# A change to a kernel

A Trainium2 kernel in Tile. Each change is traced through the code before it is run; then its result is given, and at the end why.

## The inputs

From the reference program:

~~~python
D_MODEL = 1024
BATCH = 1
SEQ = 1024
DEPTH = 1
HEAD_DIM = 64
SSM_WIDTH = 3 * D_MODEL // 8
FFT_WIDTH = D_MODEL // 4
ATT_WIDTH = D_MODEL - SSM_WIDTH - FFT_WIDTH
SSM_GROUP = 16
SSM_GROUPS = SSM_WIDTH // SSM_GROUP
SSM_STATE = 64
FFT_HEADS = FFT_WIDTH // HEAD_DIM
N_Q_HEADS = ATT_WIDTH // HEAD_DIM
N_KV_HEADS = 2
GQA_GROUP = N_Q_HEADS // N_KV_HEADS
KV_WIDTH = N_KV_HEADS * HEAD_DIM
IN_WIDTH = SSM_WIDTH + FFT_WIDTH + ATT_WIDTH + 2 * KV_WIDTH
WINDOW = 128
BLOCK = 128
KV_SPAN = 3 * BLOCK
D_FF = ((8 * D_MODEL // 3 + 255) // 256) * 256
DT_MIN = 1e-3
DT_MAX = 1e-1
RMS_EPS = 1e-6
NEG_INF = -1e30
N_ATT_HEADS = 8
ATT_HEAD_DIM = 64
ATT_WIDTH_2 = N_ATT_HEADS * ATT_HEAD_DIM
KV_LATENT = 128
IDX_HEADS = 4
IDX_DIM = 64
TOPK_MAX = 256
Q_BLOCK = 128
N_MLP_GROUPS = 8
MLP_GROUP_DIM = 64
MLP_WIDTH = N_MLP_GROUPS * MLP_GROUP_DIM
CHUNK = 128
MIX_WIDTH = ATT_WIDTH_2 + MLP_WIDTH
D_FF_2 = 2816
DEEPNORM_ALPHA = float((2 * DEPTH) ** 0.25)
LN_EPS = 1e-5
def setup_inputs(seed=0):
    out = dict(first_inputs(seed))
    for name, value in second_inputs(seed + 1).items():
        if name != "x":
            out[name + "_2"] = value
    return out
def setup_inputs(seed=0):
    import zlib
    import numpy as np
    out = dict(_drawn_inputs(seed))
    spreads = {}
    factors = {'lam_re': 6.665, 'kv_norm_g_2': 2.704}
    for name, (base, spread) in spreads.items():
        noise = np.random.default_rng([zlib.crc32(name.encode()), seed]).standard_normal(out[name].shape)
        drawn = base * np.exp(spread * noise) if base else spread * noise
        out[name] = __import__('jax').numpy.asarray(drawn.astype(out[name].dtype))
    for name, factor in factors.items():
        out[name] = (out[name] * factor).astype(out[name].dtype)
    return out
~~~

## The kernel

This version passes the check below. Parts that the changes do not touch are left out, as marked.

~~~python
from contextlib import ExitStack, contextmanager
from functools import partial
import numpy as np
import concourse.bass as bass
import concourse.tile as tile
from concourse import mybir
F32 = mybir.dt.float32
F32R = mybir.dt.float32r
I32 = mybir.dt.int32
AF = mybir.ActivationFunctionType
OP = mybir.AluOpType
AX = mybir.AxisListType.X
S = 1024
D = 1024
KT = 8
NF = 22
FF = 2816
ALPHA = float(2.0 ** 0.25)
LN_EPS = 1e-5
RMS_EPS = 1e-6
LAG = 2
TOPK_ORDER = [7, 3, 2, 6, 5, 4]
SPARSE_ORDER = [0, 1, 2, 3, 7, 4, 5, 6]
class Kern:
    def __init__(self, tc, A, C, out, ctx):
# ... lines 26 to 28 left out
        self.cst = ctx.enter_context(tc.tile_pool(name="cst", bufs=1))
        self.xt = ctx.enter_context(tc.tile_pool(name="xt", bufs=1))
        self.accp = ctx.enter_context(tc.tile_pool(name="accp", bufs=1))
        self.dram = ctx.enter_context(tc.tile_pool(name="dram", bufs=1, space=bass.MemoryType.DRAM))
        self.psA = ctx.enter_context(tc.tile_pool(name="psA", bufs=2, space=bass.MemoryType.PSUM))
        self.psB = ctx.enter_context(tc.tile_pool(name="psB", bufs=4, space=bass.MemoryType.PSUM))
        self.xh = self.xt.tile([128, KT, S], F32R, name="xh")
        self.xl = self.xt.tile([128, KT, S], F32R, name="xl")
        self.acc = self.accp.tile([128, 8, 1024], F32, name="acc")
        self.ident = self.cst.tile([128, 128], F32, name="ident")
        self.nc.sync.dma_start(out=self.ident, in_=C["ident"])
    @contextmanager
    def weights(self, raws, parts):
        with self.tc.tile_pool(name=f"wp{len(self.slots['raw'])}", bufs=1, reuse_waits="tile", side="right") as wp:
            had = {k: list(v) for k, v in self.slots.items()}
            for k, n in (("raw", raws), ("wh", parts), ("wl", parts)):
                self.slots[k] = [(wp, n)] * n + had[k]
            yield
            self.slots = had
    def slot(self, kind, shape, dt):
        s = self.slots[kind]
        s.append(s.pop(0))
        return s[-1][0].tile(list(shape), dt, name=kind, tag=kind, bufs=s[-1][1])
    def bankA(self, shape, dt=F32):
        return self.psA.tile(shape, dt, name="bA", tag="bA")
    def bankB(self, shape, dt=F32):
        return self.psB.tile(shape, dt, name="bB", tag="bB")
    def copy(self, out, in_, scale=None):
        if scale is None:
            self.nc.scalar.activation(out=out, in_=in_, func=AF.Copy)
        else:
            self.nc.scalar.activation(out=out, in_=in_, func=AF.Copy, scale=scale)
    def tt(self, out, a, b, op):
        self.nc.vector.tensor_tensor(out=out, in0=a, in1=b, op=op)
    def ts(self, out, a, s1, op0, s2=None, op1=None):
        if op1 is None:
            self.nc.vector.tensor_scalar(out=out, in0=a, scalar1=s1, scalar2=None, op0=op0)
        else:
            self.nc.vector.tensor_scalar(out=out, in0=a, scalar1=s1, scalar2=s2, op0=op0, op1=op1)
    def stt(self, out, a, s, b, op0, op1):
        self.nc.vector.scalar_tensor_tensor(out=out, in0=a, scalar=s, in1=b, op0=op0, op1=op1)
    def split(self, hi, lo, src):
        self.copy(hi, src)
        self.tt(lo, src, hi.bitcast(F32), OP.subtract)
    def mm3(self, out, wh, wl, xh, xl, start, stop):
        mm = self.nc.tensor.matmul
        mm(out, lhsT=wh, rhs=xh, start=start, stop=False)
        mm(out, lhsT=wh, rhs=xl, start=False, stop=False)
        mm(out, lhsT=wl, rhs=xh, start=False, stop=stop)
    def acc_tile(self, t, n=None):
        a = self.acc[:, t, :]
        return a if n is None else a.rearrange("p (n d) -> p n d", n=n)
    def raw(self, shape):
        return self.slot("raw", shape, F32)
    def load_cols(self, w, c0, n=256, eng=None):
        r = self.raw([128, KT, n])
        (eng or self.nc.sync).dma_start(out=r, in_=w[:, c0:c0 + n].rearrange("(k p) c -> p k c", p=128))
        return r
    def load_rows(self, w, r0, n=2):
        r = self.raw([128, n, 1024])
        self.nc.sync.dma_start(out=r, in_=w[r0:r0 + n * 128, :].rearrange("(k p) c -> p k c", p=128))
        return r
    def wsplit(self, src, shape):
        h, l = self.parts(shape)
        with self.tc.high_priority():
            self.split(h, l, src)
        return h, l
    def part(self, i, shape, dt=F32):
        return self.slot(("wh", "wl")[i], shape, dt)
    def parts(self, shape):
        return self.part(0, shape, F32R), self.part(1, shape, F32R)
    def rsqrt(self, pool, v, n, tag, y=None):
        if y is None:
            y = pool.tile([128, n], F32, name="rs_y", tag=tag + "y", bufs=2)
        t = pool.tile([128, n], F32, name="rs_t", tag=tag + "t", bufs=2)
        self.ts(t.bitcast(I32), v.bitcast(I32), 1, OP.logical_shift_right)
        self.ts(y.bitcast(I32), t.bitcast(I32), -1.0, OP.mult, float(0x5f3759df), OP.add)
        z = pool.tile([128, n], F32, name="rs_z", tag=tag + "z", bufs=2)
# ... lines 107 to 116 left out
    def down(self, gs, ws, first, after, tiles=range(8)):
# ... lines 118 to 135 left out
    def flush(self, t):
        while self.later and self.later[0][0] <= t:
            self.later.pop(0)[1]()
    def ffn(self, up, loads, w2, first, after, cut, early=None):
        def w2s(rd):
            return [self.wsplit(rd[:, j, :], [128, 1024]) for j in range(2)]
# ... lines 142 to 173 left out
    def gparts(self, pool):
        return (pool.tile([128, S], F32R, name="gh", tag="gh", bufs=3),
                pool.tile([128, S], F32R, name="gl", tag="gl", bufs=3))
    def hf(self, pool):
        return pool.tile([128, 2, 256], F32, name="hf", tag="hf", bufs=2)
    def t4(self, pool, bufs):
        return pool.tile([128, 1024], F32, name="t4", tag="t4", bufs=bufs)
    def swiglu(self, w1, w3, w2, ln, last, spill=None, early=None):
        tc, nc = self.tc, self.nc
        xh, xl = self.xh, self.xl
        with tc.tile_pool(name="ff", bufs=1, reuse_waits="tile") as pool:
# ... lines 185 to 208 left out
    def ln_rows(self, ln, scale=1.0):
        rows = self.raw([128, 2, 1024])
        for i in range(2):
            self.nc.gpsimd.dma_start(out=rows[:, i, :], in_=self.A[ln[i]].to_broadcast([128, 1024]))
        if scale != 1.0:
            self.copy(rows, rows, scale=scale)
        return rows[:, 0, :], rows[:, 1, :]
    def ln_apply(self, out, t, g, b, stats):
        z = self.acc[:, t, :]
        self.stt(out, z, stats[0][:, t, 0:1], g, OP.subtract, OP.mult)
        self.stt(out, out, stats[1][:, t:t + 1], b, OP.mult, OP.add)
    def ln_tail(self, pool, ln, eps, last, bufs=5):
        nc, acc = self.nc, self.acc
        gb = []
        mv = self.cst.tile([128, 8, 2], F32, name="mv", tag="mv", bufs=2)
        rstd = self.cst.tile([128, 8], F32, name="rstd", tag="rstd", bufs=2)
        self.stats = (mv, rstd)
        def after(t):
            st = pool.tile([128, 2, 6], F32, name="bst", tag="bst", bufs=2)
# ... lines 228 to 234 left out
            v = pool.tile([128, 2], F32, name="lnv", tag="lnv", bufs=2)
# ... lines 236 to 251 left out
    def vectors(self, parts, eng, pool):
        m = sum(k for _, k in parts)
        name = parts[0][0]
        cols = self.cst.tile([128, m], F32, name="cols_" + name)
        rows = pool.tile([m, 128], F32, name="rows_" + name)
# ... lines 257 to 264 left out
    def small_vectors(self):
        self.ones = self.cst.tile([128, 128], F32, name="ones")
        self.nc.vector.memset(self.ones, 1.0)
        self.col_at = {}
        self.vectors([("c", 8), ("g_pre_mix", 8), ("b_ada", 48)], self.nc.sync, self.cst)
    def col(self, name, k, n=1):
        return self.col_at[name][:, k:k + n]
    def mod_load(self, j, k, r, n=2, eng=None):
        (eng or self.nc.gpsimd).dma_start(out=r, in_=self.A["w_ada"][0, k * 128:(k + n) * 128, j * 1024:(j + 1) * 1024]
                               .rearrange("(k p) c -> p k c", p=128))
    def mod_add(self, a, r, k, eng=None):
        for i in range(r.shape[1]):
            cc = self.col("c", k + i)
            if eng:
                o = r[:, i, :] if k + i else a
                eng.tensor_tensor(out=o, in0=r[:, i, :], in1=cc.to_broadcast([128, 1024]), op=OP.mult)
                if k + i:
                    eng.tensor_tensor(out=a, in0=a, in1=o, op=OP.add)
            elif k + i == 0:
                self.ts(a, r[:, i, :], cc, OP.mult)
            else:
                self.stt(a, r[:, i, :], cc, a, OP.mult, OP.add)
    def mod_sum(self, j, out, a):
        ps = self.bankB([128, 8])
        for m in range(8):
            self.nc.tensor.matmul(ps[:, m:m + 1], lhsT=a[:, m * 128:(m + 1) * 128], rhs=self.ones[:, 0:1],
                                  start=True, stop=True)
        self.tt(out, ps, self.col("b_ada", 8 * j, 8), OP.add)
    def mod_steps(self, j, a, tile, eng=None, adder=None):
        for k in range(0, KT, 2):
            r = tile()
            self.mod_load(j, k, r, 2, eng or self.nc.sync)
            self.mod_add(a, r, k, adder)
            yield
    def mod_first(self, sh, sc, pool, room):
# ... lines 300 to 308 left out
        for k in range(0, 4, 2):
            r1.append(pool.tile([128, 2, 1024], F32, name="wa", tag="wa", bufs=2))
            self.mod_load(1, k, r1[-1])
        for k in range(4, KT):
            r1.append((room + [pool.tile([128, 1024], F32, name="wa7")])[k - 4][:, None, :])
# ... lines 314 to 317 left out
        cb = pool.tile([128, 8, 128], F32, name="modc")
# ... lines 319 to 339 left out
    def mod_row(self, g, gain, pool, name):
        self.tt(g, g, self.col(gain, 0, 8), OP.mult)
        ps = self.bankB([8, 128])
        self.nc.tensor.transpose(ps, g, self.ident)
        r = pool.tile([8, 128], F32, name="mrow", tag="mrow", bufs=2)
        self.copy(r, ps)
        d = self.dram.tile([1, 1024], F32, name=name)
        self.nc.gpsimd.dma_start(out=d.rearrange("o (r p) -> (o r) p", p=128), in_=r)
        return d
    def to_xt(self, xs, pair, xh, xl, pool, scale=None, bias=None, n=KT, at=0):
        nc = self.nc
        tk = slice(pair * 256, pair * 256 + 256)
# ... lines 352 to 366 left out
    def sumsq(self, out, x, junk):
        self.nc.scalar.activation(out=junk, in_=x, func=AF.Square, accum_out=out)
    def ssm_params(self, pool, tp):
        nc, A, tc = self.nc, self.A, self.tc
        tt, ts, stt = self.tt, self.ts, self.stt
        N = 24
        self.Bb = pool.tile([128, 2, N, 16], F32, name="Bb")
        self.PC = pool.tile([128, 2, N, 9], F32, name="PC")
        self.PB = pool.tile([128, 2, N, 8], F32, name="PB")
        self.Ta = pool.tile([128, 2, N, 16], F32, name="Ta")
        self.Tb = pool.tile([128, 2, N, 8], F32, name="Tb")
        self.rho = pool.tile([128, N], F32, name="rho")
        self.Ct = pool.tile([128, 3, 12, 16], F32, name="Ct")
        self.dsk = pool.tile([32, 12, 16], F32, name="dsk")
        n_t = [0]
        def tmp(dt=F32, shape=(128, N)):
            n_t[0] += 1
            return tp.tile(list(shape), dt, name=f"sp{n_t[0]}")
# ... lines 385 to 407 left out
        if True:
# ... lines 409 to 418 left out
            MAGIC = 12582912.0
# ... lines 420 to 476 left out
            PW = tmp(shape=(128, 2, N, 9))
# ... lines 478 to 482 left out
            def cmul(o, a, b, u, v):
                tt(u, a, b[0], OP.mult)
                tt(v, a[:, ::-1], b[1], OP.mult)
                tt(o[:, 0], u[:, 0], v[:, 0], OP.subtract)
                tt(o[:, 1], u[:, 1], v[:, 1], OP.add)
            def grow(T, at, m, b):
                cmul(T[:, :, :, at + m:at + 2 * m], T[:, :, :, at:at + m],
                     tuple(z[:, None, :, None].to_broadcast([128, 2, N, m]) for z in b), ub[:, :, :, :m],
                     vb[:, :, :, :m])
# ... lines 492 to 548 left out
    def ssm_input(self, b, ps, up):
        up = up.rearrange("p (s c) -> p s c", s=8)
        self.copy(up, ps.rearrange("p (c s) -> p s c", s=8)[:, ::-1, :])
        Ud = self.dram.tile([8, 16, 8, 128], F32, name=f"Ud{b}")
        self.nc.gpsimd.dma_start(out=Ud.rearrange("g c s k -> (g c) s k"), in_=up)
        return Ud
    def ssm(self, b, Ud, pool, yT):
        nc, tt = self.nc, self.tt
        q0, n0 = 4 * b, 8 * b
        n8 = slice(n0, n0 + 8)
        def T(shape, tag):
            return pool.tile(shape, F32, name=tag, tag=tag)
        cs, prep = T([128, 2, 8, 128], "cs"), T([128, 2, 8, 128], "RI")
        U, Tz = T([128, 8, 128], "U"), T([128, 8, 128], "T")
# ... lines 563 to 587 left out
        WC = T([128, 2, 2, 4, 9, 16], "WC")
        BD = Tz.rearrange("p a b -> p (a b)")[:, 0:512].rearrange("p (r n c) -> p r n c", r=2, n=8)
# ... lines 590 to 605 left out
        G = T([32, 4, 15, 16], "Gy")
# ... lines 607 to 622 left out
        Gd = self.dram.tile([4, 2, 16, 240], F32, name=f"Gd{b}")
# ... lines 624 to 627 left out
        RI = T([128, 2, 8, 128], "RI")
        R, I = RI[:, 0], RI[:, 1]
# ... lines 630 to 654 left out
        SS = T([128, 2, 8, 129], "WS")
# ... lines 656 to 701 left out
        def finish():
            self.tt(sg, sg, yT[m], OP.mult)
            self.split(ch[:, m, :], cl[:, m, :], sg)
        return finish
    def fft_weights(self, pool, tp):
        nc, C = self.nc, self.C
        self.cw = cw = pool.tile([128, 2, 2, 128], F32, name="cw")
        self.alt = pool.tile([128, 2], F32, name="alt")
        nc.gpsimd.dma_start(out=self.alt, in_=C["alt"])
        self.mid = pool.tile([128, 2, 2], F32, name="mid")
        nc.gpsimd.memset(cw, 0.0)
        wf = tp.tile([128, 2, 64], F32, name="wf")
        nc.gpsimd.dma_start(out=wf, in_=self.A["w_fft"][0].rearrange("(a h) d e -> (h d) a e", h=2))
        ph = tp.tile([128, 2, 128], F32, name="ph")
# ... lines 716 to 724 left out
        nc, C, tt = self.nc, self.C, self.tt
# ... lines 726 to 770 left out
    def stack(self, a, b, x):
        t, u = slice(0, 64), slice(64, 128)
        self.copy(a[t], x[t])
        self.copy(b[u], x[u])
        self.tt(a[u], x[t], a[t].bitcast(F32), OP.subtract)
        self.tt(b[t], x[u], b[u].bitcast(F32), OP.subtract)
    def window(self, qT, kz, v, ch, cl, pool, tile, glu, fill):
        nc, A, C = self.nc, self.A, self.C
        ba = pool.tile([128, 6, 384], F32, name="ba")
        nc.sync.dma_start(out=ba, in_=C["wbias"])
        sink = pool.tile([128, 6], F32, name="sink")
# ... lines 782 to 784 left out
        def scores(n, hs):
            kb = kbs[n]
            W = 128 * len(kb)
            off = (kb[0] - n + 1) * 128
            if n not in Ps:
                Ps[n] = tile()
                sts[n] = pool.tile([128, 5, 6], F32, name="st", tag="st", bufs=3)
            for h in hs:
# ... lines 793 to 796 left out
                nc.vector.tensor_tensor_reduce(out=Ps[n][:, h, :W], in0=ps[:, :W], in1=ba[:, h, off:off + W], scale=1.0,
                                               scalar=sink[:, h:h + 1], op0=OP.add, op1=OP.max,
                                               accum_out=sts[n][:, 0, h:h + 1])
        def offsets(n):
            st = sts[n]
            self.ts(st[:, 1, :], st[:, 0, :], -1.0, OP.mult)
            self.tt(st[:, 2, :], sink, st[:, 0, :], OP.subtract)
        def exps(n, hs):
            if n > 7:
                return
            P, st, W = Ps[n], sts[n], 128 * len(kbs[n])
            for h in hs:
                p = P[:, h, :W]
                nc.scalar.activation(out=p, in_=p, func=AF.Exp, bias=st[:, 1, h:h + 1], accum_out=st[:, 3, h:h + 1])
            if 5 in hs:
                nc.scalar.activation(out=st[:, 2, :], in_=st[:, 2, :], func=AF.Exp)
        def norm(n):
            P, st, W = Ps[n], sts[n], 128 * len(kbs[n])
            self.tt(st[:, 3, :], st[:, 3, :], st[:, 2, :], OP.add)
            nc.vector.reciprocal(out=st[:, 4, :], in_=st[:, 3, :])
            for h in range(6):
                p = P[:, h, :W]
                self.ts(p, p, st[:, 4, h:h + 1], OP.mult)
        scores(0, range(6))
        offsets(0)
# ... lines 822 to 828 left out
        for n in range(8):
# ... lines 830 to 832 left out
            def turn(i):
                if i >= len(kb):
                    return
                pt = self.bankA([128, 6, 128])
                for h in range(6):
                    nc.tensor.transpose(pt[:, h, :], P[:, h, i * 128:(i + 1) * 128], self.ident)
                PTs[i] = pool.tile([128, 6, 128], F32, name="PT", tag="PT", bufs=3)
                self.copy(PTs[i], pt)
            def out(i):
                if i >= len(kb):
                    return
                for kv in range(2):
                    r = slice(kv * 64, kv * 64 + 64)
                    nc.tensor.matmul(po[r].rearrange("p j q -> p (j q)"), lhsT=v[:, kb[i], r],
                                     rhs=PTs[i][:, 3 * kv:3 * kv + 3, :].rearrange("p j q -> p (j q)"),
                                     start=i == 0, stop=i == len(kb) - 1)
            def ahead(a):
                if N < 8:
                    scores(N, (a, a + 1))
# ... lines 852 to 873 left out
            self.copy(d, po)
            low = partial(self.tt, cl[:, 5:8, n * 128:(n + 1) * 128], po, d.bitcast(F32), OP.subtract)
        low()
    def proj(self, unit, xh, xl):
        h, l = unit
        ps = self.bankA([128, 2, 512])
        for half in range(2):
            c = slice(half * 512, half * 512 + 512)
            for k in range(KT):
                self.mm3(ps[:, half, :], h[:, k, :], l[:, k, :], xh[:, k, c], xl[:, k, c], k == 0, k == KT - 1)
        return ps
    def flat(self, ps):
        return ps.rearrange("p a n -> p (a n)")
    def first(self, gs, sh, pool, room):
# ... lines 888 to 895 left out
        def compute():
            next(mods)
            with self.tc.manual_schedule(engines={mybir.EngineType.DVE}):
                self.first_norm([self.acc_tile(t) for t in range(8)], pool, [self.bankA([128, 1024]) for _ in range(8)])
                next(mods)
                self.stt(gs, gs, 1.0, self.col("g_pre_mix", 0, 8), OP.add, OP.mult)
            for h in range(2):
                for k in range(0, KT, 2):
                    for p in (2 * h, 2 * h + 1):
                        self.to_xt([self.acc_tile(2 * p + t)[:, k * 128:] for t in range(2)], p, xh, xl, pool,
                                   gs[:, k:], sh[:, k:], 2, k)
        return compute
    def mixer1(self):
# ... lines 909 to 911 left out
        f8 = lambda name: cst.tile([128, 8], F32, name=name)
        gs, sh, self.gs_f, self.sh_f = f8("gs_m"), f8("sh_m"), f8("gs_f"), f8("sh_f")
        W = {}
        with tc.tile_pool(name="py", bufs=1, reuse_waits="tile") as py:
            yT = [py.tile([128, 1024], F32, name=f"yT{b}") for b in range(3)]
            with tc.tile_pool(name="fp", bufs=1, reuse_waits="tile") as fp:
                with tc.tile_pool(name="p1", bufs=1, reuse_waits="tile") as pp:
                    with tc.tile_pool(name="sp", bufs=1, reuse_waits="tile") as sp:
                        with tc.tile_pool(name="n1", bufs=1, reuse_waits="tile") as pool:
# ... lines 921 to 933 left out
                    def unit(r, j):
                        return self.flat(self.proj(self.wsplit(r[:, :, j * 128:(j + 1) * 128], [128, KT, 128]), xh, xl))
                    Ud = []
                    for b in range(3):
                        Ud.append(self.ssm_input(b, unit(wu[b // 2], b % 2), self.acc_tile(b)))
                    with tc.tile_pool(name="ssm", bufs=1, reuse_waits="tile") as pool:
                        for b in range(3):
# ... lines 941 to 970 left out
                with tc.tile_pool(name="att", bufs=1, reuse_waits="tile") as pool:
                    def probs():
                        return pool.tile([128, 6, 384], F32, name="P", tag="P", bufs=3)
                    def row_pair():
                        return probs().rearrange("p h k -> p (h k)")[:, :2048].rearrange("p (a c) -> p a c", a=2)
                    probs()
                    ma = [pool.tile([128, 1024], F32, name=f"ma{j}") for j in range(3)]
                    E = mybir.EngineType
                    def steps():
                        for j in range(2):
                            yield from self.mod_steps(2 + j, ma[j], row_pair, nc.sync)
                    gt = pool.tile([128, 8], F32, name="gt")
                    def fill():
                        for j, o in enumerate((gt, self.sh_f)):
                            self.mod_sum(2 + j, o, ma[j])
                            yield
                        r = self.out_rows((3, 4), self.raw([128, 2, 1024]))
                        for i, k in enumerate((3, 4)):
                            W[k] = self.wsplit(r[:, i, :], [128, 1024])
                            yield
                    mods = steps()
                    fills = fill()
                    with tc.manual_schedule(engines={E.DVE}):
                        for n in (6, 1, 1):
                            next(fft)
                            for _ in range(n):
                                next(mods)
                    for _ in self.mod_steps(4, ma[2], lambda: self.raw([128, 2, 1024]), adder=nc.gpsimd):
                        pass
                    wg = pool.tile([128, 3, 384], F32, name="wg")
                    nc.sync.dma_start(out=wg, in_=A["w_glu"][0].rearrange("(k p) c -> p k c", p=128))
                    with tc.manual_schedule(engines={E.DVE, E.PE, E.Activation}):
                        self.window(qT, kz, v, ch, cl, pool, probs, partial(self.ssm_glu, yT, ch, cl, wg), fills)
                    self.mod_sum(4, self.gs_f, ma[2])
# ... lines 1005 to 1007 left out
    def first_norm(self, xs, pool, junk=None):
        ss = pool.tile([128, len(xs)], F32, name="ss", tag="ss", bufs=2)
        for i, x in enumerate(xs):
            self.sumsq(ss[:, i:i + 1], x, junk[i] if junk else self.t4(pool, 2))
        self.ts(ss, ss, 1.0 / D, OP.mult, RMS_EPS, OP.add)
        r = self.rsqrt(pool, ss, len(xs), "fn")
        for i, x in enumerate(xs):
            if junk:
                self.copy(x, x, scale=r[:, i:i + 1])
            else:
                self.ts(x, x, r[:, i:i + 1], OP.mult)
    def residual(self, y, gt, x, out, pool, tag, bufs=5, scratch=None):
        ss = pool.tile([128, 1], F32, name="rss", tag=tag + "s", bufs=2)
        if scratch is None:
            scratch = junk = self.t4(pool, bufs)
        else:
            junk = y
        self.sumsq(ss, y, scratch)
        self.ts(ss, ss, 1.0 / D, OP.mult, RMS_EPS, OP.add)
        r = self.rsqrt(pool, ss, 1, tag)
        self.stt(junk, y, r[:, 0:1], gt, OP.mult, OP.mult)
        self.tt(out, junk, x, OP.add)
    def out_rows(self, ks, r):
        w = self.A["w_out"][0]
        for i, k in enumerate(ks):
            if k < 5:
                self.nc.sync.dma_start(out=r[:, i, :], in_=w[k * 128:(k + 1) * 128, :])
            else:
                for a in range(2):
                    r0 = 640 + 64 * (k - 5 + 3 * a)
                    self.nc.sync.dma_start(out=r[a * 64:a * 64 + 64, i, :], in_=w[r0:r0 + 64, :])
        return r
    def mixer1_out(self, W):
        tc, nc, A = self.tc, self.nc, self.A
        ch, cl = self.xh, self.xl
        self.x1d = self.dram.tile([S, D], F32, name="x1d")
        order = (3, 4, 5, 6, 7, 0, 1, 2)
        with tc.tile_pool(name="wo", bufs=1, reuse_waits="tile") as pool:
            for n in range(2, KT, 2):
                ks = order[n:n + 2]
                r = self.out_rows(ks, self.raw([128, 2, 1024]))
                for i, k in enumerate(ks):
# ... lines 1050 to 1052 left out
                    W[k] = (pool.tile([128, 1024], F32R, name=f"oh{k}"), pool.tile([128, 1024], F32R, name=f"ol{k}"))
                    self.split(*W[k], r[:, i, :])
            gt = pool.tile([128, 1024], F32, name="gtr")
            nc.gpsimd.dma_start(out=gt, in_=self.gt_row.to_broadcast([128, 1024]))
            xs = []
            for t in range(8):
                x = self.acc_tile(t)
                nc.gpsimd.dma_start(out=x, in_=A["x"][0, t * 128:(t + 1) * 128, :])
                tk = slice(t * 128, (t + 1) * 128)
                ps = self.bankA([128, 2, 512])
                for half in range(2):
                    c = slice(half * 512, half * 512 + 512)
                    for i, k in enumerate(order):
                        h, l = W[k]
                        nc.tensor.matmul(ps[:, half, :], lhsT=ch[:, k, tk], rhs=h[:, c], start=i == 0, stop=False)
                        nc.tensor.matmul(ps[:, half, :], lhsT=ch[:, k, tk], rhs=l[:, c], start=False, stop=False)
                        nc.tensor.matmul(ps[:, half, :], lhsT=cl[:, k, tk], rhs=h[:, c], start=False, stop=i == 7)
                self.residual(self.flat(ps), gt, x, x, pool, "r1", 2)
                nc.gpsimd.dma_start(out=self.x1d[tk, :], in_=x)
                xs.append(x)
                if t % 2:
                    self.first_norm(xs[t - 1:t + 1], pool)
                    self.later.append((t + LAG, lambda t=t: self.to_xt(xs[t - 1:t + 1], t // 2, ch, cl, pool, self.gs_f,
                                                                       self.sh_f)))
                self.flush(t)
            self.flush(99)
    def ffn1(self):
# ... lines 1080 to 1082 left out
        with tc.tile_pool(name="ffc", bufs=1, reuse_waits="tile") as pool:
            cw = pool.tile([128, 176], F32, name="cw")
            rows = pool.tile([88, 2, 128], F32, name="cwr")
# ... lines 1086 to 1093 left out
            def conv(u, ps, j, a, e):
                nc.scalar.activation(out=u[:, a:e], in_=ps[:, a:e], func=AF.Identity, scale=cw[:, 44 + j:45 + j],
                                     bias=cw[:, 132 + j:133 + j])
                b = max(a, 1)
                self.stt(u[:, b:e], ps[:, b - 1:e - 1], cw[:, j:j + 1], u[:, b:e], OP.mult, OP.add)
                self.stt(u[:, b - 1:e - 1], ps[:, b:e], cw[:, 88 + j:89 + j], u[:, b - 1:e - 1], OP.mult, OP.add)
            def up(f, rg, rv):
# ... lines 1101 to 1103 left out
                def mm(i, half):
                    c = slice(half * 512, half * 512 + 512)
                    h, l = us[i]
                    for k in range(KT):
                        self.mm3(ps[i][:, half, :], h[:, k, :], l[:, k, :], xh[:, k, c], xl[:, k, c], k == 0,
                                 k == KT - 1)
                def glu(a, e):
                    g, v = uv
                    nc.scalar.activation(out=g[:, a:e], in_=g[:, a:e], func=AF.Gelu_apprx_tanh)
                    self.tt(g[:, a:e], g[:, a:e], v[:, a:e], OP.mult)
                    self.split(gh[:, a:e], gl[:, a:e], g[:, a:e])
                def begin():
                    us.extend(self.wsplit(r[:, :, j:j + 128], [128, KT, 128]) for r in (rg, rv))
                def whole():
# ... lines 1118 to 1122 left out
                    for i, c in enumerate((f, NF + f)):
                        if f:
                            ps.append(self.bankA([128, 2, 512]))
                            mm(i, 0)
                        mm(i, 1)
                        uv.append(self.t4(pool, 5))
                        conv(uv[i], self.flat(ps[i]), c, 0, 1024)
                    glu(0, 1024)
                def one():
                    begin()
                    for i, c in enumerate((f, NF + f)):
                        ps.append(self.bankA([128, 2, 512]))
                        mm(i, 0)
                        uv.append(self.t4(pool, 5))
                        conv(uv[i], self.flat(ps[i]), c, 0, 512)
                    glu(0, 384)
                def two():
                    for i, c in enumerate((f, NF + f)):
                        mm(i, 1)
                        conv(uv[i], self.flat(ps[i]), c, 512, 1024)
                    glu(384, 1024)
# ... lines 1144 to 1146 left out
            def early(f):
                if f == 0:
                    ma.append(pool.tile([128, 1024], F32, name="ma"))
                    for _ in self.mod_steps(5, ma[0], lambda: self.raw([128, 2, 1024])):
                        pass
                elif f == 8:
                    g = pool.tile([128, 8], F32, name="gt")
                    self.mod_sum(5, g, ma[0])
                    self.gt_row = self.mod_row(g, "g_post_ffn", pool, "gt_f")
            gt = []
            scr = pool.tile([128, 1024], mybir.dt.bfloat16, name="scr")
            def tail(t):
                if t == 0:
                    gt.append(self.raw([128, 1024]))
                    nc.gpsimd.dma_start(out=gt[0], in_=self.gt_row.to_broadcast([128, 1024]))
                x = self.t4(pool, 5)
                nc.gpsimd.dma_start(out=x, in_=self.x1d[t * 128:(t + 1) * 128, :])
                self.residual(acc[:, t, :], gt[0], x, x, pool, "r2", scratch=scr)
                self.copy(acc[:, t, :], x, scale=2.0 * ALPHA)
                pair.append(x)
                if t % 2:
                    xs = pair[-2:]
                    self.later.append((t + LAG, lambda: self.to_xt(xs, t // 2, xh, xl, pool)))
            self.ffn(up, lambda f: (self.load_cols(wu, f * 128), self.load_cols(wu, FF + f * 128)), A["w_down"][0],
                     True, tail, 3, early)
    def mixer2(self):
# ... lines 1173 to 1175 left out
        tt, ts, stt, copy = self.tt, self.ts, self.stt, self.copy
# ... lines 1177 to 1182 left out
        E = mybir.EngineType
        with tc.tile_pool(name="p2", bufs=1, reuse_waits="tile") as p2:
            cc = self.raw([128, 2048])
            cn, cT = cc[:, :1024].rearrange("p (t c) -> p t c", t=8), cc[:, 1024:]
            uk, uv = cc[:, :512], cc[:, 512:1024]
            wi = p2.tile([128, 8, 4], F32, name="wi")
            with tc.tile_pool(name="p3", bufs=1, reuse_waits="tile") as p3, \
                    tc.manual_schedule(engines={E.PE, E.DVE, E.Activation}):
                sc = p3.tile([128, n], F32, name="sc")
                caus = p3.tile([128, 3, 128], F32, name="caus")
                nc.gpsimd.dma_start(out=caus, in_=C["caus"])
                junk = p3.tile([128, 1024], mybir.dt.bfloat16, name="junk")
                c0 = p3.tile([128, 6], F32, name="c0")
                kvg = p2.tile([128, 128], F32, name="kvg")
                nc.gpsimd.dma_start(out=kvg, in_=A["kv_norm_g_2"].to_broadcast([128, 128]))
                def cut(r):
                    return self.wsplit(r, [128, KT, 128])
                def proj(u):
                    return self.flat(self.proj(u, xh, xl))
                def turned(x):
                    ps = self.bankA([128, 8, 128])
                    for t in range(8):
                        tp(ps[:, t, :], x[:, t * 128:(t + 1) * 128], ident)
                    return ps
                def count(b, out, v, op):
                    nc.vector.tensor_scalar(out=junk[:, :(b + 1) * 128], in0=sc[:, off[b]:off[b] + (b + 1) * 128],
                                            scalar1=v, scalar2=None, op0=op, op1=OP.add, accum_out=out)
                r = self.load_cols(w, 896, 68)
                h, l = self.parts([128, KT, 128])
# ... lines 1212 to 1223 left out
                for i in range(2):
                    tt(kl[i * 64:i * 64 + 64], kd, kh[0:64].bitcast(F32), OP.subtract)
                iq = p3.tile([128, 4, 1024], F32R, name="iq", tag="q")
                u1 = cut(r[:, :, 128:256])
# ... lines 1228 to 1235 left out
                def index(b, hd):
                    W = (b + 1) * 128
                    s = sc[:, off[b]:off[b] + W]
                    ps = self.products(iq[:, hd, b * 128:(b + 1) * 128], hd % 2, kh, kl, W)
                    rl = p3.tile([128, 1024], F32, name="rl", tag="rl", bufs=2)
                    nc.scalar.activation(out=rl[:, :W].rearrange("p (a n) -> p a n", a=1 + (W > 512)), in_=ps,
                                         func=AF.Relu, scale=0.125)
                    if hd == 0:
                        ts(s, rl[:, :W], wi[:, b, 0:1], OP.mult)
# ... lines 1245 to 1250 left out
                def latent():
# ... lines 1252 to 1263 left out
                    sq = p3.tile([128, 1024], F32, name="sq", tag="rl", bufs=2).rearrange("p (t c) -> p t c", t=8)
                    nc.gpsimd.tensor_tensor(out=sq, in0=cn, in1=cn, op=OP.mult)
                    yield
                    ss = p2.tile([128, 8], F32, name="css")
# ... lines 1268 to 1280 left out
                def zload(q):
                    zr[q] = self.load_cols(w, 964 + 256 * q, 256)
                    zw[q] = []
                def zcut(q):
                    i = len(zw[q])
                    zw[q].append(self.wsplit(zr[q][:, 4 * i:4 * i + 4, :], [128, 4, 256]))
                def zt(q, t):
                    tk = slice(t * 128, (t + 1) * 128)
                    ps = self.bankB([128, 256])
                    for k in range(KT):
                        hh, ll = (x[:, k % 4, :] for x in zw[q][k // 4])
                        self.mm3(ps, xh[:, k, tk], xl[:, k, tk], hh, ll, k == 0, k == KT - 1)
                    nc.scalar.activation(out=acc[:, t, q * 256:(q + 1) * 256], in_=ps, func=AF.Gelu_apprx_tanh)
                zload(2)
                lat = latent()
                S = [(b, hd) for hh in (0, 2) for b in (7, 6, 5, 4, 3, 2) for hd in (hh, hh + 1)]
# ... lines 1297 to 1309 left out
                gb = p3.tile([128, 1024], F32, name="ggb", tag="rl", bufs=2)
# ... lines 1311 to 1316 left out
                Q = []
                qr, qu = {}, {}
                def qload(i):
                    qr[i] = self.load_cols(w, 256 * i, 256)
                def qcut(j):
                    qu[j] = cut(qr[j // 2][:, :, j % 2 * 128:j % 2 * 128 + 128])
                def queries(j):
                    if not Q:
                        Q.append(p3.tile([128, 4, 1024], F32, name="Q", tag="q"))
# ... lines 1326 to 1336 left out
                def do(f, *a):
                    steps.append(partial(f, *a))
                def chunk(f, *a):
                    do(f, *a)
                    steps.append(None)
                order = [(2, t) for t in range(2, 8)] + [(q, t) for q in (3, 0, 1) for t in range(8)]
                nxt = {2: 3, 3: 0, 0: 1}
# ... lines 1344 to 1369 left out
                PACE = 0.78
# ... lines 1371 to 1384 left out
                def keys(j):
                    ps = self.bankA([128, 2, 512])
                    for a in range(2):
                        mm(ps[:, a, :], lhsT=uk[:, j * 128:(j + 1) * 128], rhs=cT[:, a * 512:a * 512 + 512],
                           start=True, stop=True)
                    ab = self.parts([128, 1024])
                    self.stack(*ab, self.flat(ps))
                    K.extend(ab)
                def values(m):
                    ps = self.bankB([128, 512])
                    mm(ps, lhsT=cT[:, m * 128:(m + 1) * 128], rhs=uv, start=True, stop=True)
                    copy(v[m], ps)
# ... lines 1397 to 1406 left out
    def products(self, q, odd, kh, kl, W):
        mm = self.nc.tensor.matmul
        ps = self.bankA([128, 2, 512])
        r = slice(odd * 64, odd * 64 + 64)
        n = 1 + (W > 512)
        L = W // n
        for a in range(n):
            k = slice(a * L, a * L + L)
            mm(ps[:, a, :L], lhsT=q, rhs=kh[:, k], start=True, stop=False)
            mm(ps[:, a, :L], lhsT=q[r], rhs=kl[r, k], start=False, stop=True)
        return ps[:, :n, :L]
    def topk(self, sc, off, caus, c0, count, pool):
        nc = self.nc
        tt, ts, stt = self.tt, self.ts, self.stt
        B = TOPK_ORDER
# ... lines 1422 to 1424 left out
        nt = pool.tile([128, 18], F32, name="nt")
        nc.gpsimd.dma_start(out=nt, in_=self.C["nt511"])
        n = [0]
        def sm(m=6, dt=F32):
            n[0] += 1
            return pool.tile([128, m], dt, name=f"tk{n[0]}")
        junk2 = pool.tile([128, 1024], mybir.dt.bfloat16, name="junk2")
# ... lines 1432 to 1436 left out
        def flip(i, b):
            if i < 3:
                ts(sl[b], sl[b], sg[:, i:i + 1], OP.mult)
            else:
                self.copy(sl[b], sl[b], scale=sg[:, i:i + 1])
            tt(dg[b], dg[b], keep, OP.min)
# ... lines 1443 to 1449 left out
        for bit in range(30, -1, -1):
            ts(cand, v, 1 << bit, OP.bitwise_or)
            for i, b in enumerate(B):
# ... lines 1453 to 1455 left out
                else:
                    nc.scalar.activation(out=junk2[:, :(b + 1) * 128], in_=sl[b], func=AF.Sign, scale=-1.0, bias=cf,
                                         accum_out=ct[:, i:i + 1])
            yield
            tt(ok, ct, lim, OP.is_le)
# ... lines 1461 to 1463 left out
        for g in range(2):
# ... lines 1465 to 1481 left out
            for i, b in reversed(list(enumerate(gB))):
                W = (b + 1) * 128
# ... lines 1484 to 1486 left out
                e = pool.tile([128, 1024], F32, name="tke", tag="rl", bufs=2)
                cum = pool.tile([128, 1024], F32, name="tkc", tag="rl", bufs=2)
# ... lines 1489 to 1492 left out
                stt(sl[b], sl[b], vf[:, i:i + 1], e[:, :W], OP.is_gt, OP.add)
                nc.scalar.activation(out=sl[b], in_=sl[b], func=AF.Copy, scale=1e30, bias=-1e30)
                yield
        yield
    def gmlp(self, pool, wr, gb):
        nc, A, C, acc = self.nc, self.A, self.C, self.acc
        wx = pool.tile([128, 10, 128], F32, name="wx", tag="q")
# ... lines 1500 to 1509 left out
        bs = pool.tile([128, 8], F32, name="bs")
# ... lines 1511 to 1513 left out
        mv = pool.tile([128, 8, 2], F32, name="gmv")
        v = pool.tile([128, 8], F32, name="gv")
        yield
        for t in range(8):
            st = pool.tile([128, 6], F32, name="gst", tag="gst", bufs=2)
            nc.vector.bn_stats(out=st, in_=acc[:, t, 512:])
            nc.vector.bn_aggr(out=mv[:, t, :], in_=st)
            if t == 3:
                yield
# ... lines 1523 to 1525 left out
        for t in range(8):
            x = acc[:, t, 512:]
            self.ts(x, x, mv[:, t, 0:1], OP.subtract, r[:, t:t + 1], OP.mult)
            nc.gpsimd.tensor_tensor(out=x, in0=x, in1=g, op=OP.mult)
            nc.gpsimd.tensor_tensor(out=x, in0=x, in1=b, op=OP.add)
# ... lines 1531 to 1542 left out
    def sparse(self, sc, off, caus, Q, K, v, fill, room, pool):
        nc, xh, xl, copy = self.nc, self.xh, self.xl, self.copy
        mm = nc.tensor.matmul
        U = [(b, j) for b in SPARSE_ORDER for j in range(4)]
        half = (slice(0, 64), slice(64, 128))
        ql, sts, rcs, pos = {}, {}, {}, {}
        def prep(b, hh):
            js, tk = slice(2 * hh, 2 * hh + 2), slice(b * 128, (b + 1) * 128)
            ql[b, hh] = l = pool.tile([128, 2, 128], F32R, name="ql", tag="ql", bufs=2)
            for x, r in zip((xh[:, js, tk], xl[:, js, tk]), half):
                for d in half:
                    nc.vector.tensor_copy(out=x[d], in_=Q[r, js, tk])
                self.tt(l[r], Q[r, js, tk], x[r].bitcast(F32), OP.subtract)
        def score(u, o):
            if u >= len(U):
                return
            b, j = U[u]
            hd = 2 * j + o
            W = (b + 1) * 128
            n = 1 + (W > 512)
            L = W // n
            r = half[o]
            if not o:
                sts[u] = pool.tile([128, 4, 2], F32, name="sst", tag="sst", bufs=5)
            st = sts[u][:, :, o:o + 1]
            ps = self.bankA([128, 2, 512])
            for a in range(n):
                k = slice(a * L, a * L + L)
                mm(ps[:, a, :L], lhsT=(xh, xl)[o][:, j, b * 128:(b + 1) * 128], rhs=K[hd][:, k], start=True, stop=False)
                mm(ps[:, a, :L], lhsT=ql[b, j // 2][r, j % 2, :], rhs=K[hd][r, k], start=False, stop=True)
            if b < 2:
                bias = caus[:, 1 - b:2, :].rearrange("p a b -> p (a b)")
            else:
                bias = sc[:, off[b]:off[b] + W]
            p = self.acc_tile(hd)[:, :W]
            nc.vector.tensor_tensor_reduce(out=p.rearrange("p (a n) -> p a n", a=n), in0=ps[:, :n, :L],
                                           in1=bias.rearrange("p (a n) -> p a n", a=n), scale=1.0, scalar=-3.0e38,
                                           op0=OP.add, op1=OP.max, accum_out=st[:, 0])
            self.ts(st[:, 1], st[:, 0], -1.0, OP.mult)
            nc.scalar.activation(out=p, in_=p, func=AF.Exp, bias=st[:, 1], accum_out=st[:, 2])
        def sums(u):
            if u >= len(U):
                return
            st = sts[u]
            nc.vector.reciprocal(out=st[:, 3, :], in_=st[:, 2, :])
            rcs[u] = pool.tile([128, 2, 64], F32, name="rc", tag="rc", bufs=5)
            nc.gpsimd.tensor_copy(out=rcs[u], in_=st[:, 3, :, None].to_broadcast([128, 2, 64]))
        steps = [(u, m) for u, (b, j) in enumerate(U) for m in range(0, b + 1, 2)]
        PT = room.rearrange("p (s i o q) -> p s i o q", s=4, i=2, o=2)
        def turn(s):
            if s >= len(steps):
                return
            u, m = steps[s]
            b, j = U[u]
            n = min(2, b + 1 - m)
            pt = self.bankB([128, 2, 2, 128])
            for i in range(n):
                for o in range(2):
                    nc.tensor.transpose(pt[:, i, o, :], self.acc_tile(2 * j + o)[:, (m + i) * 128:(m + i + 1) * 128],
                                        self.ident)
            d = PT[:, s % 4, :n]
            if s % 4 == 3:
                nc.vector.tensor_copy(out=d, in_=pt[:, :n])
            else:
                copy(d, pt[:, :n])
        def out(s):
            u, m = steps[s]
            b, j = U[u]
            if not m:
                pos[u] = self.bankB([128, 512])
            for i in range(min(2, b + 1 - m)):
                for o in range(2):
                    hd = 2 * j + o
                    mm(pos[u][half[o], :128], lhsT=v[m + i][:, hd * 64:hd * 64 + 64], rhs=PT[:, s % 4, i, o, :],
                       start=m + i == 0, stop=m + i == b)
        def finish(u):
            b, j = U[u]
            tk = slice(b * 128, (b + 1) * 128)
            po = pos[u]
            nc.tensor.transpose(po[:, 128:256], rcs[u].rearrange("p v d -> p (v d)"), self.ident)
            rb = pool.tile([128, 128], F32, name="rb", tag="rb", bufs=2)
            nc.vector.tensor_copy(out=rb, in_=po[:, 128:256])
            self.tt(rb, po[:, :128], rb, OP.mult)
            copy(xh[:, j, tk], rb)
            self.tt(xl[:, j, tk], rb, xh[:, j, tk].bitcast(F32), OP.subtract)
        prep(SPARSE_ORDER[0], 0)
        prep(SPARSE_ORDER[0], 1)
        yield
        for u in range(3):
            for o in range(2):
                score(u, o)
            sums(u)
        turn(0)
        turn(1)
        for s, (u, m) in enumerate(steps):
            b, j = U[u]
            if not m and j % 2 == 0 and u + 4 < len(U):
                nb, nj = U[u + 4]
                prep(nb, nj // 2)
            if not m:
                score(u + 3, 0)
            turn(s + 2)
            if m == b // 4 * 2:
                score(u + 3, 1)
                sums(u + 3)
            out(s)
            if m + 2 > b:
                finish(u)
                if u % 4 == 1:
                    next(fill, None)
    def mixer2_out(self):
# ... lines 1654 to 1656 left out
        for _ in range(1):
            self.slots['raw'].append(self.slots['raw'].pop(0))
        with tc.tile_pool(name="wo2", bufs=1, reuse_waits="tile") as pool:
            W = []
            for k in range(0, KT, 2):
                r = self.load_rows(w, k * 128)
                for i in range(2):
                    if k + i < 4:
                        W.append(self.wsplit(r[:, i, :], [128, 1024]))
                    else:
                        h = pool.tile([128, 1024], F32R, name=f"oh{k + i}")
                        l = pool.tile([128, 1024], F32R, name=f"ol{k + i}")
                        self.split(h, l, r[:, i, :])
                        W.append((h, l))
            stats = self.stats
            g1, b1 = self.ln_rows(("ln1_g_2", "ln1_b_2"), ALPHA)
            tail = self.ln_tail(pool, ("ln2_g_2", "ln2_b_2"), LN_EPS, False, 4)
            for t in range(8):
                tk = slice(t * 128, (t + 1) * 128)
                nc.sync.dma_start(out=acc[:, t, :], in_=self.x2d[tk, :])
                ps = self.bankA([128, 2, 512])
                for half in range(2):
                    c = slice(half * 512, half * 512 + 512)
                    for k in range(KT):
                        h, l = W[k]
                        nc.tensor.matmul(ps[:, half, :], lhsT=xh[:, k, tk], rhs=h[:, c], start=k == 0, stop=False)
                        nc.tensor.matmul(ps[:, half, :], lhsT=xh[:, k, tk], rhs=l[:, c], start=False, stop=False)
                        nc.tensor.matmul(ps[:, half, :], lhsT=xl[:, k, tk], rhs=h[:, c], start=False, stop=k == 7)
                z = acc[:, t, :]
                self.ln_apply(z, t, g1, b1, stats)
# ... lines 1687 to 1690 left out
    def run(self):
        with self.weights(2, 2):
            W = self.mixer1()
            with self.weights(1, 2):
                self.mixer1_out(W)
                self.rest()
    def rest(self):
        A = self.A
        self.ffn1()
        self.x2d = self.dram.tile([S, D], F32, name="x2d")
# ... lines 1701 to 1704 left out
        def early(f):
            if f:
                return
            g, b = self.ln_rows(("ln2_g_2", "ln2_b_2"), 2.0 * ALPHA)
            for t in range(8):
                self.ln_apply(self.acc[:, t, :], t, g, b, stats)
        self.swiglu(A["ffn2_w1_2"][0], A["ffn2_w3_2"][0], A["ffn2_w2_2"][0], ("ln3_g_2", "ln3_b_2"), True,
                    early=early)
def constants():
# ... lines 1714 to 1722 left out
    alt = np.tile((-1.0) ** np.arange(128)[:, None], (1, 2))
# ... lines 1724 to 1732 left out
    return {
        "caus": caus,
        "nt511": np.concatenate([last + q - 510, np.tile(np.repeat([[-1, -2]], 3), (128, 1)),
                                 np.tile(last + 128 + [0, 0, 0, 1, 1, 1], (128, 1))], 1).astype(f),
        "tri": (kk[:, None] <= kk[None, :]).astype(f),
        "ident": np.eye(128, dtype=f),
        "m16": np.tile(np.eye(16, dtype=f), (2, 1)),
# ... lines 1740 to 1743 left out
_INS = [
# ... lines 1745 to 1750 left out
def kernel(**inputs):
# ... lines 1752 to 1756 left out
    A = {n: nc.dram_tensor("in_" + n, a.shape, F32, kind="ExternalInput").ap() for n, a in arrays.items()}
    C = {n: nc.dram_tensor("const_" + n, a.shape, F32, kind="ExternalInput").ap() for n, a in consts.items()}
    out = nc.dram_tensor("out", (1, S, D), F32, kind="ExternalOutput").ap()
# ... lines 1760 to 1767 left out
~~~

## The check

Each version is built for the chip and then run in the instruction-level simulator with its race detector on. The run must end, and the outputs must be finite and agree with the reference within bounds. A version can fail by a data race, a semaphore race, a deadlock, NaN or inf, wrong values, a read of memory that it has not written, or a refusal by the build. The simulator fills memory that was never written with NaN and refuses most reads of bytes that still belong to an earlier tile. Tile gives a tile its slot at its first write; tiles of one tag take their slots in the order in which the code first writes them, while other ready work may be reordered; a deadlock over slots is found when the kernel is built. The race detector takes semaphore waits and drains, with what follows from them, as order. Queue order serves between TensorE's matmuls and transposes, except in the row-tile case below; on another engine it does not order a compute instruction's write after an earlier compute instruction's read, whatever the distance. It also counts as data races, when nothing orders them, two engines on one PSUM bank and 32-partition quadrant, reads included; two matmuls from different row tiles of one tiling mode into one bank and quadrant; and two Pool instructions in which different Q7 cores both read or both write the same 16 partitions, the cores being counted from each operand's start partition. A wait on an engine's compute instruction covers its earlier compute instructions. Most reads of SBUF or PSUM bytes last written under another tensor's name are refused, padding included.

## Change 1, to the kernel above

~~~diff
--- before.py
+++ after.py
@@ -1187,7 +1187,7 @@
             uk, uv = cc[:, :512], cc[:, 512:1024]
             wi = p2.tile([128, 8, 4], F32, name="wi")
             with tc.tile_pool(name="p3", bufs=1, reuse_waits="tile") as p3, \
-                    tc.manual_schedule(engines={E.PE, E.DVE, E.Activation}):
+                    tc.manual_schedule(engines={E.PE, E.DVE, E.Activation, E.Pool}):
                 sc = p3.tile([128, n], F32, name="sc")
                 caus = p3.tile([128, 3, 128], F32, name="caus")
                 nc.gpsimd.dma_start(out=caus, in_=C["caus"])
@@ -1551,8 +1551,8 @@
             ql[b, hh] = l = pool.tile([128, 2, 128], F32R, name="ql", tag="ql", bufs=2)
             for x, r in zip((xh[:, js, tk], xl[:, js, tk]), half):
                 for d in half:
-                    nc.vector.tensor_copy(out=x[d], in_=Q[r, js, tk])
-                self.tt(l[r], Q[r, js, tk], x[r].bitcast(F32), OP.subtract)
+                    nc.gpsimd.tensor_copy(out=x[d], in_=Q[r, js, tk])
+                nc.gpsimd.tensor_tensor(out=l[r], in0=Q[r, js, tk], in1=x[r].bitcast(F32), op=OP.subtract)
         def score(u, o):
             if u >= len(U):
                 return
@@ -1579,10 +1579,10 @@
                                            in1=bias.rearrange("p (a n) -> p a n", a=n), scale=1.0, scalar=-3.0e38,
                                            op0=OP.add, op1=OP.max, accum_out=st[:, 0])
             self.ts(st[:, 1], st[:, 0], -1.0, OP.mult)
-            nc.scalar.activation(out=p, in_=p, func=AF.Exp, bias=st[:, 1], accum_out=st[:, 2])
+            late.append(lambda: nc.scalar.activation(out=p, in_=p, func=AF.Exp, bias=st[:, 1], accum_out=st[:, 2]))
+            if o:
+                late.append(lambda: sums(u))
         def sums(u):
-            if u >= len(U):
-                return
             st = sts[u]
             nc.vector.reciprocal(out=st[:, 3, :], in_=st[:, 2, :])
             rcs[u] = pool.tile([128, 2, 64], F32, name="rc", tag="rc", bufs=5)
@@ -1625,13 +1625,18 @@
             self.tt(rb, po[:, :128], rb, OP.mult)
             copy(xh[:, j, tk], rb)
             self.tt(xl[:, j, tk], rb, xh[:, j, tk].bitcast(F32), OP.subtract)
+        late = []
+        def due():
+            for f in late:
+                f()
+            late.clear()
         prep(SPARSE_ORDER[0], 0)
         prep(SPARSE_ORDER[0], 1)
         yield
         for u in range(3):
             for o in range(2):
                 score(u, o)
-            sums(u)
+            due()
         turn(0)
         turn(1)
         for s, (u, m) in enumerate(steps):
@@ -1642,9 +1647,9 @@
             if not m:
                 score(u + 3, 0)
             turn(s + 2)
+            due()
             if m == b // 4 * 2:
                 score(u + 3, 1)
-                sums(u + 3)
             out(s)
             if m + 2 > b:
                 finish(u)
~~~

### Trace

1. The diff, hunk by hunk.
 - `manual_schedule(engines={... E.Pool})`: Pool instructions inside the `p3` scope now keep program order.
 - `prep`: the four copies and two subtractions move from VectorE to Pool; they touch `Q`, `xh`, `xl` and tag `ql`.
 - `score`: Exp and, for `o == 1`, `sums(u)` go into the list `late` instead of being issued.
 - `sums`: the guard on `u` goes.
 - `late` and `due()` are new; the start loop calls `due()` instead of `sums(u)`.
 - Main loop: `due()` stands after `turn(s + 2)`; `sums(u + 3)` after `score(u + 3, 1)` goes.

2. Pool in manual order. Could program order alone deadlock? The `gpsimd` calls printed in this scope are DMAs, products in `gmlp` and `latent`, an addition in `gmlp`, `rcs` copies and now `prep`. Each printed Pool instruction needs results from calls that precede it in the trace, such as `rcs[u]` after its reciprocal. Program order then closes no printed cycle. Lines of `gmlp`, `sparse` callers and `rest` that are left out are not judged.

3. Operand legality in `prep`. `Q` is an SBUF tile of `p3`, `xh`, `xl` and `ql` are SBUF too. The rule that GpSimd cannot reach PSUM is therefore not touched. The copies use 64 partitions, reading from 0 or 64 and writing to 0 or 64. The subtraction has both inputs and output at `r`. Types are F32 and F32R, as they were on VectorE.

4. Dependencies inside `prep`. The subtraction reads `x[r]`, which the copy with `d == r` wrote, and Tile tracks that read after write. For `r = half[1]`, the operands start at partition 64, and cores counted from there are 0 to 3 in both the copy and the subtraction. The cores agree within `prep`.

5. `prep` against the `rcs` copy. Does a different core serve the same partitions? `nc.gpsimd.tensor_copy(out=rcs[u], ...)` spans 128 partitions from 0, so core 4 writes 64 to 79; the `prep` copy to `x[64:128]` has core 0 there. At s = 0, `prep(1, 0)` follows the copies for `rcs[0]` to `rcs[2]`. Its `ql` slot was last read by the score matmuls of units 0 and 1, which are issued before `rcs[2]` and do not cover it. The bytes differ (`xh` and `rcs`). The Trainium skill's page on the GPSIMD engine says consecutive Pool instructions are no barrier between cores, and names stale reads as the harm. By the check's wording on partitions this is a possible data race; whether a wait from the scheduler happens to lie between is not shown. It stays open as a risk.

6. Names and closures. `late` is assigned after `score` is defined but before the first call, so the closure finds it. `p`, `st` and `u` belong to each call of `score`, so the delayed functions hold the right tile. For `u >= len(U)`, `score` returns before it appends, so the removed guard in `sums` is covered by that return.

7. Slots. Tag `sst` has 5 slots and `rc` has 5. At unit u, `sts[u + 3]` is opened, its slot last used by unit u - 2, whose `sums` is long past. `rcs[u + 3]` may now be written one step later, with its predecessor `rcs[u - 2]` read in `finish(u - 2)`. No slot cycle appears.

8. Does every `turn` come after the Exp of the unit it transposes? First trips. U is (0,0), (0,1), (0,2), (0,3), (1,0) and so on. Blocks 0 and 1 give one step per unit, since `range(0, b + 1, 2)` is only m = 0, so s = u for units 0 to 7. The start loop issues scores 0 to 2 and `due()` after each pair, so units 0 to 2 are exponentiated; `turn(0)` and `turn(1)` are sound.
 - s = 0: `score(3, 0)` appends Exp(3,0). `turn(2)` reads unit 2, complete. `due()` issues Exp(3,0). As `b // 4 * 2` is 0, `score(3, 1)` then appends Exp(3,1) and `sums(3)`. These remain in `late`.
 - s = 1: `score(4, 0)` appends. `turn(3)` transposes `acc_tile(6)` and `acc_tile(7)`. Only then does `due()` issue Exp(3,1).
 So `turn(3)` reads head 7 before its Exp, in trace order.

9. Could the scheduler put Exp(3,1) before that transpose? Dependencies follow trace order: the transpose reads what `tensor_tensor_reduce` wrote, and the later in-place Exp must wait for it. PE and Activation are also under `manual_schedule`. The transpose therefore takes raw biased scores on every schedule, with no race.

10. How far this reaches. The same happens for the odd head of units 4 to 7 (s = 2 to 5). Unit 8 is (2,0): `score(8, 1)` is issued at s = 5, `turn(8)` at s = 6 comes before its `due()`, so it is stale as well. For unit 9, the score is issued at s = 6, `due()` at s = 7, and its first step is 10, turned at s = 8: sound. A middle trip with b = 7 has four steps per unit; `score(u + 3, 1)` at m = 2 leaves steps before the turn.

11. What numbers flow. For block 2, the bias is `sc`, and `topk` ends with `scale=1e30, bias=-1e30`. Keys not selected thus carry about -1e30; with 384 keys and at most 256 chosen, many rows have them. Raw scores of -1e30 pass the transpose and the copy to `PT`, and `out` multiplies them by `v`, giving about 1e30. `finish` scales by a reciprocal of sums that is at least about 1/384, so `xh` holds roughly 1e27 to 1e30, finite still.

12. Next consumer. `mixer2_out` multiplies by the output weights into `acc`, and layer-norm statistics follow (`ln_tail`, partly left out). A variance of values near 1e27 or more exceeds the fp32 limit of about 3e38, so inf arises, and the reciprocal root and products turn that into inf or NaN. The causal bias of blocks 0 and 1 comes from `constants`, left out, but block 2 suffices.

13. Weighing. The missed Exp in steps 8 to 12 is met on every schedule: `turn(s + 2)` stands before `due()` while units have one step each. The huge mask values make it overflow rather than stay finite. The Pool core overlap of step 5 stays open as a risk. Finite but wrong values would need the statistics not to overflow. The forecast is a failure with inf or NaN.

Verdict before the run: it produces NaN or inf (chance of passing: 3 in 100).

### Result

The version produced NaN or inf.

~~~text
NonfiniteError: bst_16683 has 508 nonfinite elements, 33.07291666666667%
~~~

## Trying a fix

Step 8: `turn(3)` takes head 7 before Exp(3,1). `bst` has 128 x 2 x 6 = 1536 elements; 508 is four in each of 127 rows, likely block 0's rows with masked keys. Missing is a flush before the even score. Step 5's Pool core overlap perhaps needs mending as well.

~~~diff
--- before.py
+++ after.py
@@ -1587,5 +1587,6 @@
             nc.vector.reciprocal(out=st[:, 3, :], in_=st[:, 2, :])
             rcs[u] = pool.tile([128, 2, 64], F32, name="rc", tag="rc", bufs=5)
-            nc.gpsimd.tensor_copy(out=rcs[u], in_=st[:, 3, :, None].to_broadcast([128, 2, 64]))
+            for d in half:
+                nc.gpsimd.tensor_copy(out=rcs[u][d], in_=st[d, 3, :, None].to_broadcast([64, 2, 64]))
         steps = [(u, m) for u, (b, j) in enumerate(U) for m in range(0, b + 1, 2)]
         PT = room.rearrange("p (s i o q) -> p s i o q", s=4, i=2, o=2)
@@ -1645,4 +1646,5 @@
                 nb, nj = U[u + 4]
                 prep(nb, nj // 2)
+            due()
             if not m:
                 score(u + 3, 0)
~~~

The new `due()` issues the odd Exp and its `sums` before `turn(s + 2)`; the even Exp stays behind the transposes. Two half copies into `rcs` put cores 0 to 3 on partitions 64 to 127, as `prep` does. The remaining risk is a full-height Pool instruction in left-out lines near `prep`, unordered against it and hidden until now by the nonfinite stop. No slot count changes, so passing is likelier than not. Chance of passing: 72 in 100.

The patched version passed the check.

The run confirms the first `due()`: it cures the order, since the odd Exp is now traced before `turn(s + 2)`. It gives up deferring that Exp past those transposes. The split `rcs` copy was not tested alone, so "needs mending as well" is unproven. Full-height Pool work is also printed, in `gmlp`, not just "in left-out lines". That the nonfinite stop had hidden a Pool race, as "hidden until now" says, is not shown either. The patched version was not run on a chip.

## Why change 1 failed

Traced order fixes what a read takes, and a later in-place write must wait for that read. Before the change `score` issued each Exp itself, right after the maximum and its negation, so every `turn` of that unit was traced after it. The link from the masked scores, near `NEG_INF = -1e30`, to overflow in the statistics is likely, not certain, because the causal constant and the statistics lines are left out. A chip would compute the same wrong values in the failing version; not run.

The trace in hindsight. Step 8 decided it, and step 9 holds too: no schedule can mend the traced order. Recounted: the odd heads of units 3 to 8 are stale and unit 9, turned at s = 8, is sound. Step 12 reached overflow through block 2 and the left-out statistics lines; the count in the message points likely to block 0, its causal constant also left out. Step 5's doubt, the `prep` copies against the `rcs` copy on Pool: the patched version splits that copy, so its clean run shows neither that the split was needed nor that it was not. The hazard of two cores on the same 16 partitions is real on trn2. Steps 2 and 7 found no cycle over Pool order or slots, and the patched version, which keeps both, built and ran.

To carry over. When an in-place step is deferred to a queue, run the loop by hand where units have the fewest steps, and check that the flush is traced before the first consumer of each buffer.
